# A change to a kernel

A Trainium2 kernel in raw Bass. Each change is traced through the code before it is run; then its result is given, and at the end why.

## The inputs

From the reference program:

~~~python
D_MODEL = 1024
BATCH = 1
SEQ = 256
DEPTH = 2
N_MIXERS = 2
N_NSA_LAYERS = (DEPTH + 1) // 2
N_HG_LAYERS = DEPTH // 2
EPS = 1e-6
ROPE_THETA = 10000.0
NSA_HEADS = 16
NSA_KV_GROUPS = 4
NSA_HPG = NSA_HEADS // NSA_KV_GROUPS
NSA_HEAD_DIM = D_MODEL // NSA_HEADS
NSA_Q_W = NSA_HEADS * NSA_HEAD_DIM
NSA_KV_W = NSA_KV_GROUPS * NSA_HEAD_DIM
NSA_IN = 2 * NSA_Q_W + 6 * NSA_KV_W + 3 * NSA_HEADS
CMP_BLOCK = 32
CMP_STRIDE = 16
CMP_HIDDEN = 4 * NSA_HEAD_DIM
SEL_BLOCK = 64
SEL_TOPK = 16
WINDOW = 512
NSA_QBLOCK = 128
HG_EXPAND = 128
HG_HEADS = D_MODEL // HG_EXPAND
HG_KDIM = HG_EXPAND
HG_VDIM = D_MODEL // HG_HEADS
HG_K_W = HG_HEADS * HG_KDIM
HG_V_W = HG_HEADS * HG_VDIM
HG_IN = 2 * HG_K_W + 2 * HG_V_W
HG_CHUNK = 64
kernel_name = "nsa_hgrn2_interleaved_hybrid"
_drawn_inputs = setup_inputs
def setup_inputs(seed: int = 0) -> dict:
    key = jax.random.key(seed)
    ks = jax.random.split(key, 16)
    nrm = lambda k, shape: jax.random.normal(k, shape, jnp.float32)
    w = lambda k, shape, fan_in: nrm(k, shape) * fan_in ** -0.5
    hd = NSA_HEAD_DIM
    return {
        "x": nrm(ks[0], (BATCH, SEQ, D_MODEL)),
        "norm_w": 1.0 + 0.01 * nrm(ks[1], (DEPTH, D_MODEL)),
        "nsa_w_in": w(ks[2], (N_NSA_LAYERS, D_MODEL, NSA_IN), D_MODEL),
        "nsa_pe_k": 0.02 * nrm(ks[3], (N_NSA_LAYERS, CMP_BLOCK, hd)),
        "nsa_pe_v": 0.02 * nrm(ks[4], (N_NSA_LAYERS, CMP_BLOCK, hd)),
        "nsa_wk1": w(ks[5], (N_NSA_LAYERS, CMP_BLOCK * hd, CMP_HIDDEN), CMP_BLOCK * hd),
        "nsa_wk2": w(ks[6], (N_NSA_LAYERS, CMP_HIDDEN, hd), CMP_HIDDEN),
        "nsa_wv1": w(ks[7], (N_NSA_LAYERS, CMP_BLOCK * hd, CMP_HIDDEN), CMP_BLOCK * hd),
        "nsa_wv2": w(ks[8], (N_NSA_LAYERS, CMP_HIDDEN, hd), CMP_HIDDEN),
        "nsa_w_out": w(ks[9], (N_NSA_LAYERS, NSA_Q_W, D_MODEL), NSA_Q_W),
        "hg_w_in": w(ks[10], (N_HG_LAYERS, D_MODEL, HG_IN), D_MODEL),
        "hg_lb_logits": 0.5 * nrm(ks[11], (DEPTH, HG_K_W)),
        "hg_norm": 1.0 + 0.01 * nrm(ks[12], (N_HG_LAYERS, HG_V_W)),
        "hg_w_out": w(ks[13], (N_HG_LAYERS, HG_V_W, D_MODEL), HG_V_W),
        "final_norm": 1.0 + 0.01 * nrm(ks[14], (D_MODEL,)),
    }
def setup_inputs(seed=0):
    import zlib
    import numpy as np
    out = dict(_drawn_inputs(seed))
    spreads = {}
    factors = {'norm_w': 6.819,
     'nsa_pe_k': 8.0,
     'nsa_pe_v': 32.893,
     'hg_norm': 60.462,
     'final_norm': 33.144}
    for name, (base, spread) in spreads.items():
        noise = np.random.default_rng([zlib.crc32(name.encode()), seed]).standard_normal(out[name].shape)
        drawn = base * np.exp(spread * noise) if base else spread * noise
        out[name] = __import__('jax').numpy.asarray(drawn.astype(out[name].dtype))
    for name, factor in factors.items():
        out[name] = (out[name] * factor).astype(out[name].dtype)
    return out
~~~

## The kernel

This version passes the check below. Parts that the changes do not touch are left out, as marked.

~~~python
from contextlib import ExitStack
import numpy as np
import concourse.bass as bass
from concourse import mybir
P = 128
D = 1024
S = 256
KT = D // P
TT = S // P
UW = 512
H, G, R, HD = 16, 4, 4, 64
CB, CS, NC, NP_ = 32, 16, 15, 32
CH = 256
HH = 8
EPS = 1e-6
NEG = -1e30
NQ = 4
IDLE = (5, 1)
LEVELS = [1, 2, 4, 8, 16, 32, 64]
F32 = mybir.dt.float32
FR = mybir.dt.float32r
BF16 = mybir.dt.bfloat16
U8 = mybir.dt.uint8
ALU = mybir.AluOpType
ACT = mybir.ActivationFunctionType
AX = mybir.AxisListType
NSA_Q, NSA_KC, NSA_KS, NSA_KW, NSA_GL, NSA_Z = 0, 1024, 1536, 2048, 2560, 2608
UNITS = [("nsa", NSA_KS), ("nsa", NSA_KC), ("nsa", NSA_KW), ("nsa", NSA_Q), ("nsa", NSA_Q + UW),
# ... lines 29 to 32 left out
V_V0, V_V1, V_F0, V_Q0, V_F1, V_Q1, V_Z0, V_Z1, V_O0, V_O1 = range(9, 19)
NRAW = 2
NS = 4
S_BANKS = (4, 5, 6, 3)
PT_BANKS = (7, 1)
ITEMS = [(0, gp, 2 * gp + g2, rp, None) for gp in range(2) for rp in range(2) for g2 in range(2)]
ITEMS += [(1, gp, 2 * gp + g2, rp, b) for gp in range(2) for rp in range(2) for b in range(2)
          for g2 in range(2)]
NI = len(ITEMS)
NPAIR = NI // 2
JOBS = [(i, gp) for i in range(2) for gp in range(2)]
PAIR_JOB = [JOBS.index(ITEMS[2 * m][:2]) for m in range(NPAIR)]
JOB_LAST = [max(m for m in range(NPAIR) if PAIR_JOB[m] == j) for j in range(4)]
Z_GROUPS = [("pb", u, m2) for u in (U_Z0, U_Z1) for m2 in range(2)]
Z_BANKS = (2, 3, 2, 0)
Z_LAG = 2
Z_ORDER = [(V_Z0, 0), (V_Z1, 0), (V_Z0, 1), (V_Z1, 1)]
STEPS_L = ["diag"] + LEVELS
LAST_LV = len(LEVELS)
BEFORE = (3, 2, 2, 3, 3, 2, 1)
AMONG = (12, 14, 16, 18, 20, 22)
ACT_TURNS = (6, 8, 9, 10, 12, 14, 16, 17, 18, 19, 20, 21)
def schedule():
    out = []
    def add(*step, banks=()):
        out.append((step, tuple(banks)))
    def pa(u, t, bank, slices=range(4)):
        for sl in slices:
            add("pa", u, t, sl, banks=(bank,))
    def pb(u, m2, bank, slices=range(4)):
        for sl in slices:
            add("pb", u, m2, sl, banks=(bank,))
    def stage(j):
        for half in range(2):
            add("stage", j, half, banks=(4 + half,))
# ... lines 68 to 105 left out
    def filler(n):
        for _ in range(n):
            if fill:
                step, bank = fill.pop(0)
                add(*step, banks=(bank,))
# ... lines 111 to 152 left out
    for hh, (uf, uq) in enumerate(((V_F0, V_Q0), (V_F1, V_Q1))):
        pb(uf, 0, 2)
        pb(uf, 1, 3)
        pb(uq, 0, 0)
        pb(uq, 1, 1)
    zs = [(("pa", u, t, sl), 2 * (u - V_Z0) + t) for u, t in Z_ORDER for sl in range(4)]
    for lv in range(len(STEPS_L)):
        for hh in range(2):
            for c in range(TT):
                add("lev", lv, hh, c, banks=(4 + 2 * hh + c,))
        for _ in range(2 - lv % 2):
            step, bank = zs.pop(0)
            add(*step, banks=(bank,))
    for hh in range(2):
# ... lines 167 to 170 left out
    for hh in range(2):
        add("o", 0, hh, banks=(hh,))
    for step, bank in zs:
# ... lines 174 to 176 left out
    for hh in range(2):
# ... lines 178 to 186 left out
def bank_key(step):
    if step[0] in ("pa", "pb"):
        return step[:3]
    if step[0] == "pv":
        return ("pv", PAIR_JOB[step[1]])
    return step
SCHEDULE = schedule()
def bank_uses():
    uses, filled, last = {}, [0] * 8, {}
    open_ = {}
    for n, (step, banks) in enumerate(SCHEDULE):
        for b in banks:
            key = bank_key(step)
# ... lines 200 to 207 left out
USES, LAST = bank_uses()
UNIT_FIRST, UNIT_LAST = {}, {}
for _n, (_step, _) in enumerate(SCHEDULE):
    if _step[0] in ("pa", "pb"):
        UNIT_FIRST.setdefault(_step[1], _n)
        UNIT_LAST[_step[1]] = _n
def split_places():
    places, before = ({}, {}), 0
    for u in range(2, len(UNITS)):
        free, used = UNIT_LAST[u - 2], UNIT_FIRST[u]
        for q in range(NQ):
            before = n = max(before, min(used - 1, free + SPREAD[u][q]))
            assert n < used
            places[0].setdefault(n, []).append((u, q))
            places[1].setdefault(min(used - 1, n + LAG.get(u, 2)), []).append((u, q))
    return places
FIRST_ORDER = (("w", 0), ("h", 0), ("h", 1), ("w", 1), ("h", 2), ("h", 3), ("w", 2), ("w", 3), ("h", 4), ("h", 5), ("w", 4),
               ("h", 6), ("h", 7), ("w", 5), ("w", 6), ("w", 7))
def split_count(u, kk):
    return kk + 1 if u == 0 else KT + NQ * (u - 1) + kk // 2 + 1
SPREAD = {U_KW: (3, 3, 4, 5), U_Q0: (9, 10, 11, 12), U_Q1: (5, 6, 7, 8), U_Z0: (6, 8, 10, 12),
          U_Z1: (3, 4, 9, 11), U_O0: (12, 18, 32, 39), U_O1: (32, 38, 46, 54), V_V0: (0, 0, 0, 2),
          V_V1: (0, 0, 1, 1), V_F0: (0, 0, 0, 0), V_Q0: (0, 0, 1, 3), V_F1: (0, 4, 4, 5),
          V_Q1: (1, 2, 2, 4), V_Z0: (0, 0, 2, 3), V_Z1: (3, 4, 11, 23), V_O0: (0, 3, 5, 8),
          V_O1: (4, 5, 5, 6)}
GATED_LAG = 2
LAG = {U_O0: 4, U_O1: 4}
SPLIT_HI_AT, SPLIT_LO_AT = split_places()
def program(nc, t_in, out):
    with ExitStack() as ctx:
        def sb(name, shape, dt=F32, scope=ctx):
            return scope.enter_context(nc.sbuf_tensor(name, shape, dt))
# ... lines 240 to 255 left out
        c_valid = sb("c_valid", [P, TT])
        l_mask = sb("l_mask", [P, len(LEVELS) - 1, HD], U8)
        pe_t = sb("pe_t", [P, 2, CS])
        w2 = sb("w2", [P, 2, 2, HD])
# ... lines 260 to 308 left out
        qa = sb("qa", [P, HH, S], F32, hg)
        kb = sb("kb", [P, HH, S], F32, hg)
        fg = sb("fg", [P, HH, S], F32, hg)
        ft = sb("ft", [P, HH, S], F32, hg)
        attn = sb("attn", [P, TT, HH, P], F32, hg)
        l_land = attn[:].rearrange("p t h q -> p (t h q)")[:, 0:len(LEVELS) * P].rearrange("p (l q) -> p l q", q=P)
        attx = sb("attx", [P, HH, P], F32, hg)
        v_hg = sb("v_hg", [P, TT, D], F32, hg)
# ... lines 317 to 321 left out
        bank = [ctx.enter_context(nc.psum_tensor(f"bank{b}", [P, 512], F32)) for b in range(8)]
        def sem(name):
            return ctx.enter_context(nc.semaphore(name))
# ... lines 325 to 331 left out
        levels_in = sem("levels_in")
        masks_cast = sem("masks_cast")
        attn_zero = sem("attn_zero")
        halves_set = sem("halves_set")
        wg_in = sem("wg_in")
# ... lines 337 to 383 left out
        lb_e = sem("lb_e")
        f_lin = sem("f_lin")
        k_lin = sem("k_lin")
        q_f = sem("q_f")
        qa_up = sem("qa_up")
        kb_up = sem("kb_up")
        ft_up = sem("ft_up")
        z_g = sem("z_g")
        o_sq = sem("o_sq")
# ... lines 393 to 398 left out
        def wait_full(eng, key):
            b, k = USES[key]
            eng.wait_ge(filled[b], k + 1)
        def wait_taken(eng, key):
            b, k = USES[key]
            eng.wait_ge(drained[b], k + 1)
        def taken(key):
            return drained[USES[key][0]]
        def bk(key):
            return bank[USES[key][0]]
        def wait_residual(eng, u, t):
            wait_taken(eng, ("pa", u, t))
            wait_taken(eng, ("pa", u + 1, t))
        def wait_unit_used(eng, u):
            wait_full(eng, bank_key(SCHEDULE[UNIT_LAST[u]][0]))
        def wait_pv(eng, it):
            m = it // 2
            if m == JOB_LAST[PAIR_JOB[m]]:
                wait_full(eng, ("pv", PAIR_JOB[m]))
            else:
                eng.wait_ge(pv_done, m + 1 - sum(j < m for j in JOB_LAST))
        def z_rows(group):
            return zT[:, 2 * group:2 * group + 2].rearrange("p k s -> p (k s)")
        def bc(ap, n, at):
            shape = list(ap.shape)
            return ap.unsqueeze(at).broadcast_to(shape[:at] + [n] + shape[at:])
        def level_totals(s, hh):
            hs = slice(4 * hh, 4 * hh + 4)
            if s == 1:
                return fg[:, hs]
            at = S - 2 * S // s
            return ft[:, hs, at:at + S // s]
        def later(ap, s):
            return ap.rearrange("p (b u s) -> p b u s", u=2, s=s)[:, :, 1]
        def totals(s, hh):
            return level_totals(s, hh).rearrange("p h (b u) -> p h b u", u=2)
        def scale_item(pool, it):
            pool.wait_ge(scale_d, it + 1)
            nb = 4 if ITEMS[it][0] == 0 else 2
            v = lambda ap: ap.rearrange("p (a b) -> p a b", a=nb)
            pb_ = prob[:, it % (NS + 1)]
            nc.gpsimd.tensor_tensor(v(pb_), v(pb_), bc(scl[:, it, 0:nb], 512 // nb, 2),
                                    ALU.mult).then_inc(scaled, 1)
        def split_parts(u, q):
            if u not in (U_Z0, U_Z1):
                sl = slice(2 * q, 2 * q + 2)
                return [(w_hi[:, u % 2, sl], raw[:, u % NRAW, sl], w_lo[:, u % 2, sl])]
            tile = lambda w, kk: w[:, u % 2, kk].rearrange("p (r g d) -> p r g d", r=R, d=HD)
            return [(tile(w_hi, kk), raw[:, u % NRAW, kk].rearrange("p (g r d) -> p r g d", r=R, d=HD), tile(w_lo, kk))
                    for kk in (2 * q, 2 * q + 1)]
        CONST_LOADS = [(rope_c[:], t_in["c_rope_c"]), (c_mask[:], t_in["c_mask"]),
# ... lines 450 to 453 left out
        N_CONST = len(CONST_LOADS)
        STAGE = [(U_KS, 0), (U_KS, 1), (U_KW, 0), (U_KW, 1), (U_Q0, 0), (U_Q0, 1), (U_Q1, 0), (U_Q1, 1)]
        block = ctx.enter_context(nc.Block())
        def load_w1(eng, kv):
            w = t_in["w1" + kv].rearrange("(a j d) h -> a d j h", a=2, d=HD)
            for a in range(2):
                eng.dma_start(w1[a * HD:(a + 1) * HD], w[a]).then_inc(w1_in["kv".index(kv)], 16)
        @block.sync
        def _(sp):
            sp.dma_start(x[:, 0], t_in["x"][0:P, :]).then_inc(x_in[0], 16)
            for u, (kind, col) in enumerate(UNITS):
                if u == 1:
                    sp.dma_start(rope[:], t_in["c_rope"]).then_inc(rope_in, 16)
# ... lines 467 to 498 left out
        def raw_count(u):
            return 16 * sum(4 if UNITS[m][0] == "nsa_out" else 2 for m in range(u % NRAW, u + 1, NRAW) if m >= NRAW)
        @block.tensor
        def _(pe):
            def mm(o, lhsT, rhs, start, stop):
                return nc.tensor.matmul(o, lhsT, rhs, start=start, stop=stop, skip_group_check=True)
            def parts(u, kk):
                pe.wait_ge(lo_done, split_count(u, kk))
            def act_ready(L, t, u):
                if u in (U_O0, U_O1):
                    pe.wait_ge(y_lo, 2 * t + 2)
                elif u in (V_O0, V_O1):
                    for q in range(2):
                        wait_taken(pe, ("yT", t, q))
                else:
                    for q in range(2 if L else 4):
                        wait_taken(pe, ("hT", L, t, q))
            for n, (step, banks) in enumerate(SCHEDULE):
                kind = step[0]
                key = bank_key(step)
# ... lines 519 to 550 left out
                elif kind == "pa" and step[1] == 0:
                    _, u, t, sl = step
                    two = (2 * sl, 2 * sl + 1)
                    hi = [h_hi[:, kk, t * P:(t + 1) * P] for kk in two]
                    for j, kk in enumerate(two):
                        pe.wait_ge(hi_done, split_count(u, kk))
                        pe.wait_ge(h0_hi, KT * t + kk + 1)
                        mm(ps[:], hi[j], w_hi[:, u, kk], kk == 0, False)
                    for j, kk in enumerate(two):
                        parts(u, kk)
                        mm(ps[:], hi[j], w_lo[:, u, kk], False, False)
                        wait_taken(pe, ("hT", 0, t, kk // 2))
                        m = mm(ps[:], h_lo[:, kk, t * P:(t + 1) * P], w_hi[:, u, kk], False, kk == KT - 1)
                elif kind == "pa":
# ... lines 565 to 567 left out
                    for kk in (2 * sl, 2 * sl + 1):
# ... lines 569 to 572 left out
                        m = mm(ps[:], h_lo[:, kk, t * P:(t + 1) * P], w_hi[:, u % 2, kk], False, kk == KT - 1)
                elif kind == "pb":
                    _, u, m2, sl = step
                    if m2 == 0 and sl == 0:
# ... lines 577 to 593 left out
                elif kind == "cmp1":
                    kv = step[1]
                    wait_taken(pe, ("pb", U_KC, kv))
                    pe.wait_ge(flat_zero, 1)
                    pe.wait_ge(w1_in[kv], 32)
# ... lines 599 to 648 left out
                elif kind == "s":
# ... lines 650 to 659 left out
                    if i == 0:
                        m = mm(ps[:], ident_b[:], bc(tri_b[:], 4, 1), False, True)
                    else:
                        m = mm(ps[:].rearrange("p (r k q) -> p r k q", r=2, k=2)[:, :, 1], ident_b[:], bc(tri_b[:], 2, 1), False, True)
                elif kind == "pt":
                    it = step[1]
# ... lines 666 to 668 left out
                elif kind == "pv":
# ... lines 670 to 679 left out
                    for it in pair:
# ... lines 681 to 684 left out
                        m = mm(o, v_tok[:, kt, vb, g], probs, False, last_of_bank)
                elif kind == "lev":
                    _, lv, hh, c = step
                    if lv == 0:
                        for m2 in range(2):
                            wait_taken(pe, ("pb", (V_Q0, V_Q1)[hh], m2))
                        pe.wait_ge(k_lin, hh + 1)
                    elif lv == 1:
                        pe.wait_ge(q_f, hh + 1)
                    else:
                        pe.wait_ge(qa_up, 2 * (lv - 2) + hh + 1)
                        pe.wait_ge(kb_up, 2 * (lv - 2) + hh + 1)
                    for j in range(4):
                        h = 4 * hh + j
                        if lv == LAST_LV:
                            m = mm(ps[0:HD, j * HD:(j + 1) * HD], kb[:, h, c * P:c * P + HD], qa[:, h, c * P + HD:(c + 1) * P], True, True)
                            continue
                        for e in range(2):
                            half = slice(c * P + e * HD, c * P + (e + 1) * HD)
                            rows = slice(e * HD, (e + 1) * HD)
                            if lv == 0:
                                m = mm(ps[rows, j * HD:(j + 1) * HD], kb[:, h, half], qa[:, h, half], True, True)
                            else:
                                s = LEVELS[lv - 1]
                                o = ps[rows, j * HD // 2:(j + 1) * HD // 2].rearrange("p (b s) -> p b s", s=s)
                                m = mm(o, kb[:, h, half], later(qa[:, h, half], s), True, True)
                elif kind == "cross":
                    hh = step[1]
                    lv = len(STEPS_L)
                    pe.wait_ge(qa_up, 2 * (lv - 2) + hh + 1)
                    pe.wait_ge(kb_up, 2 * (lv - 2) + hh + 1)
                    for j in range(4):
                        h = 4 * hh + j
                        m = mm(ps[:, j * P:(j + 1) * P], kb[:, h, 0:P], qa[:, h, P:2 * P], j == 0, j == 3)
                elif kind == "o":
                    _, c, hh = step
                    wait_taken(pe, ("lev", LAST_LV, hh, c))
                    pe.wait_ge(halves_set, 8)
                    if c == 1:
                        wait_taken(pe, ("cross", hh))
                    for j in range(4):
                        h = 4 * hh + j
                        o = ps[:, j * P:(j + 1) * P]
                        m = mm(o, attn[:, c, h], v_hg[:, c, h * P:(h + 1) * P], j == 0, c == 0 and j == 3)
                        if c == 1:
                            m = mm(o, attx[:, h], v_hg[:, 0, h * P:(h + 1) * P], False, j == 3)
# ... lines 731 to 740 left out
        HI_KEYS = [step for step, _ in SCHEDULE if step[0] == "yT" or step[:2] == ("hT", 1)]
        def squares(act, norm, t):
            unused = stg[:, 0].rearrange("p c q -> p (c q)") if norm == 0 else xn_1 if (norm, t) == (1, 0) else junk[:]
            nc.scalar.activation(unused, x[:, t], ACT.Square, accum_out=stat[:, norm, 0, t:t + 1]).then_inc(sumsq, 1)
            act.wait_ge(sumsq, TT * norm + t + 1)
            act.wait_ge(eps_set, 1)
            nc.scalar.activation(stat[:, norm, 1, t:t + 1], stat[:, norm, 0, t:t + 1], ACT.Sqrt,
                                 scale=1.0 / D, bias=eps_t[:]).then_inc(root, 1)
        @block.scalar
        def _(act):
            def split_hi(u, quarters=range(NQ)):
                if u >= 2:
                    wait_unit_used(act, u - 2)
                if u >= NRAW:
                    act.wait_ge(raw_in[u % NRAW], raw_count(u))
                for q in quarters:
                    if u == 1:
                        act.wait_ge(second_in[q // 2], 16)
                    for dst, src, _ in split_parts(u, q):
                        m = nc.scalar.activation(dst, src, ACT.Copy)
                    m.then_inc(hi_done, 1)
            def h0_hi_part(t, kk):
                wait_full(act, ("hT", 0, t, kk // 2))
                ps = bk(("hT", 0, t, kk // 2))
                nc.scalar.activation(h_hi[:, kk, t * P:(t + 1) * P], ps[:, kk % 2 * P:(kk % 2 + 1) * P], ACT.Copy,
                                     scale=g_cols[:, kk:kk + 1]).then_inc(h0_hi, 1)
# ... lines 767 to 770 left out
            wait_taken(act, ("gc",))
            for n, (step, _) in enumerate(SCHEDULE):
                kind, key = step[0], bank_key(step)
                if LAST.get(key) == n:
# ... lines 775 to 796 left out
                    elif kind == "pa" and step[1] in (U_KS, U_KW, U_Q0, U_Q1):
# ... lines 798 to 801 left out
                        if step[1] in (U_KS, U_KW):
                            nc.scalar.activation(stg[:, j % 2, 0:4].rearrange("p g (u d) -> p g u d", u=2),
                                                 bc(rp[:, 2, 0:G * HD].rearrange("p (g d) -> p g d", d=HD), 2, 2), ACT.Copy).then_inc(r_hi, 1)
                        else:
                            nc.scalar.activation(stg[:, j % 2, :, 0:HD], rp[:, 2].rearrange("p (h d) -> p h d", d=HD), ACT.Copy).then_inc(r_hi, 1)
# ... lines 807 to 860 left out
                    elif kind == "s":
# ... lines 862 to 871 left out
                        m.then_inc(taken(key), 1)
                    elif kind == "pb" and step[1] in (U_Z0, U_Z1):
                        group = Z_GROUPS.index(key)
                        act.wait_ge(z_scaled, group + 1)
                        nc.scalar.activation(ps[:], z_rows(group), ACT.Tanh, scale=0.5).then_inc(z_tanh, 1)
                    elif kind == "pa" and step[1] in (V_V0, V_V1):
                        u, t = step[1], step[2]
                        wait_full(act, key)
                        nc.scalar.activation(v_hg[:, t, (u - V_V0) * UW:(u - V_V0 + 1) * UW], ps[:], ACT.Copy).then_inc(taken(key), 1)
                    elif kind == "pb" and step[1] in (V_F0, V_F1, V_Q0, V_Q1):
                        u, m2 = step[1], step[2]
                        is_f = u in (V_F0, V_F1)
                        h0 = 4 * (u in (V_F1, V_Q1)) + 2 * m2
                        wait_full(act, key)
                        nc.scalar.activation((fg if is_f else qa)[:, h0:h0 + 2], ps[:].rearrange("p (k s) -> p k s", k=2),
                                             ACT.Sigmoid if is_f else ACT.Silu).then_inc(taken(key), 1)
                    elif kind == "pa" and step[1] in (V_Z0, V_Z1):
                        u, t = step[1], step[2]
                        wait_full(act, key)
                        nc.scalar.activation(z_hg[:, t, (u - V_Z0) * UW:(u - V_Z0 + 1) * UW], ps[:], ACT.Silu).then_inc(taken(key), 1)
                    elif kind == "lev" and step[1] == LAST_LV - 1:
                        _, lv, hh, c = step
                        wait_taken(act, key)
                        act.wait_ge(attn_zero, 1)
                        for e in range(2):
                            rows = slice(e * HD, (e + 1) * HD)
                            nc.scalar.activation(attn[rows, c, 4 * hh:4 * hh + 4, rows], attd[rows, c, 4 * hh:4 * hh + 4],
                                                 ACT.Copy).then_inc(halves_set, 1)
                    elif kind == "o":
# ... lines 901 to 908 left out
                    elif kind == "pv":
# ... lines 910 to 912 left out
                        nc.scalar.activation(h_hi[half], zT[half], ACT.Copy).then_inc(y_hi, 1)
                    if key == ("pb", U_KC, 1):
                        act.wait_ge(wg_in, 16)
                        nc.scalar.activation(wg_hi[:], wg[:], ACT.Copy).then_inc(wg_hi_d, 1)
                        act.wait_ge(const_in, 16 * N_CONST)
                        nc.scalar.activation(tri_b[:], tri, ACT.Copy).then_inc(idents, 1)
                    if key == ("pb", V_F0, 0):
                        act.wait_ge(levels_in, 16)
                        for e in range(2):
                            rows = slice(e * HD, (e + 1) * HD)
                            nc.scalar.activation(l_mask[rows], l_land[rows, 0:len(LEVELS) - 1, rows], ACT.Copy).then_inc(masks_cast, 1)
                    if key == ("pa", U_O1, 0):
                        wait_residual(act, U_O0, 0)
# ... lines 926 to 948 left out
        def _(dve):
            steps = [0]
            def step_(ins):
                ins.then_inc(vec_step, 1)
                steps[0] += 1
            def settled():
                dve.wait_ge(vec_step, steps[0])
            V = nc.vector
            def split_lo(u, quarters=range(NQ)):
                for q in quarters:
                    dve.wait_ge(hi_done, split_count(u, 2 * q))
                    for hi, src, lo in split_parts(u, q):
                        m = V.tensor_tensor(lo, src, hi.bitcast(F32), ALU.subtract)
                    m.then_inc(lo_done, 1)
            def gated_lo(job):
                i, gp = JOBS[job]
                half = (slice(None), slice(4 * gp, 4 * gp + 4), slice(i * P, (i + 1) * P))
                dve.wait_ge(y_hi, job + 1)
                V.tensor_tensor(h_lo[half], zT[half], h_hi[half].bitcast(F32), ALU.subtract).then_inc(y_lo, 1)
            def norm(nrm, t, dst, g_n, sig):
                dve.wait_ge(root, TT * nrm + t + 1)
                V.reciprocal(stat[:, nrm, 2, t:t + 1], stat[:, nrm, 1, t:t + 1]).then_inc(rstd, 1)
                dve.wait_ge(rstd, TT * nrm + t + 1)
                dve.wait_ge(g_in[g_n], 16)
                V.scalar_tensor_tensor(dst, x[:, t], stat[:, nrm, 2, t:t + 1], g_row[:], ALU.mult, ALU.mult).then_inc(sig, 1)
# ... lines 974 to 995 left out
            def h0_lo_part(t, kk):
                hk = ("hT", 0, t, kk // 2)
                dve.wait_ge(h0_hi, KT * t + kk // 2 * 2 + 2)
                part = (slice(None), kk, slice(t * P, (t + 1) * P))
                m = V.scalar_tensor_tensor(h_lo[part], bk(hk)[:, kk % 2 * P:(kk % 2 + 1) * P], g_cols[:, kk:kk + 1],
                                           h_hi[part].bitcast(F32), ALU.mult, ALU.subtract)
                if kk % 2:
                    m.then_inc(taken(hk), 1)
            def rstd_diag(t):
                dve.wait_ge(root, t + 1)
                V.reciprocal(stat[:, 0, 2, t:t + 1], stat[:, 0, 1, t:t + 1]).then_inc(rstd, 1)
                dve.wait_ge(rstd, t + 1)
                dve.wait_ge(ident_in, 16)
                V.tensor_scalar(diag[:, t], ident[:], stat[:, 0, 2, t:t + 1], None, ALU.mult).then_inc(diag_set, 1)
            for n, (step, _) in enumerate(SCHEDULE):
                kind, key = step[0], bank_key(step)
                if LAST.get(key) == n:
# ... lines 1013 to 1030 left out
                    elif kind == "yT" or (kind == "hT" and step[1] == 1):
                        t, q = (step[2], step[3]) if kind == "hT" else (step[1], step[2])
                        dve.wait_ge(taken_hi, HI_KEYS.index(step) + 1)
                        hs = (slice(None), slice(4 * q, 4 * q + 4), slice(t * P, (t + 1) * P))
                        V.tensor_tensor(h_lo[hs], ps[:].rearrange("p (k s) -> p k s", k=4), h_hi[hs].bitcast(F32),
                                        ALU.subtract).then_inc(taken(key), 1)
                    elif kind == "pa" and step[1] in (U_KS, U_KW, U_Q0, U_Q1):
# ... lines 1038 to 1053 left out
                        dve.wait_ge(rstd, t + 1)
                        V.scalar_tensor_tensor(a, xin, rs, bc(co, nh, 1), ALU.mult, ALU.mult)
                        V.scalar_tensor_tensor(b_[:, :, 0:hf], xin[:, :, hf:HD], rs, bc(si[:, 0:hf], nh, 1), ALU.mult, ALU.mult)
                        if is_k:
                            V.scalar_tensor_tensor(b_[:, :, hf:HD], xin[:, :, 0:hf], rs, bc(si[:, hf:HD], nh, 1), ALU.mult,
                                                   ALU.mult).then_inc(r_ab, 1)
                            V.tensor_scalar(v_tok[:, t, (U_KS, U_KW).index(u)].rearrange("p g d -> p (g d)"), ps[:, G * HD:UW],
                                            rs, None, ALU.mult).then_inc(taken(key), 1)
                        else:
                            V.scalar_tensor_tensor(b_[:, :, hf:HD], xin[:, :, 0:hf], rs, bc(si[:, hf:HD], nh, 1), ALU.mult,
                                                   ALU.mult).then_inc(taken(key), 1)
                    elif key[0:2] == ("pb", U_KC):
                        kv = step[2]
                        wait_full(dve, key)
# ... lines 1068 to 1070 left out
                        both = ps[:].rearrange("p (j s) -> p j s", j=2)
                        V.tensor_tensor(both, both, bc(rs_row, 2, 1), ALU.mult).then_inc(kc_scaled, 1)
                        dve.wait_ge(kc_scaled, kv + 1)
                        for g in range(G):
                            src = ps[(g % 2) * HD:(g % 2 + 1) * HD, (g // 2) * S:(g // 2 + 1) * S].rearrange("p (n j) -> p j n", j=CS)
                            V.tensor_tensor(flat[0:HD, kv, :, g], src, bc(pe_t[0:HD, kv], CS, 2), ALU.add)
                            m = V.tensor_tensor(flat[HD:P, kv, :, g, 0:NC], src[:, :, 1:CS], bc(pe_t[HD:P, kv], NC, 2), ALU.add)
                        m.then_inc(taken(key), 1)
                        if kv == 1:
# ... lines 1080 to 1082 left out
                            settled()
                            V.tensor_tensor(lb[:, 1:3], lbl[:], bc(lb[:, 0], 2, 1), ALU.subtract).then_inc(lb_v, 1)
                    elif kind == "gl":
                        wait_full(dve, key)
                        V.tensor_tensor(ps[0:48, 0:S], ps[0:48, 0:S], rs_row[0:48], ALU.mult).then_inc(gl_scaled, 1)
                    elif kind == "pb" and step[1] in (U_Z0, U_Z1):
                        wait_full(dve, key)
                        both = lambda ap: ap.rearrange("p (j s) -> p j s", j=2)
                        V.tensor_tensor(both(z_rows(Z_GROUPS.index(key))), both(ps[:]), bc(rs_row, 2, 1), ALU.mult).then_inc(z_scaled, 1)
                    elif kind == "cmp2" and step[1] == 0:
                        wait_full(dve, key)
# ... lines 1094 to 1102 left out
                        lo2 = kcs[:, 1].rearrange("p (u d) -> p u d", u=2)
                        step_(V.tensor_copy(hi2, bc(kcr[:, 2], 2, 1)))
                        settled()
                        V.tensor_tensor(lo2, bc(kcr[:, 2], 2, 1), hi2.bitcast(F32), ALU.subtract).then_inc(kc_v, 1)
                    elif kind == "cmp2":
                        dve.wait_ge(zeros, 3)
# ... lines 1109 to 1113 left out
                    elif kind == "glT":
                        wait_taken(dve, key)
                        gc = gate[:].rearrange("p t (h b) -> p t h b", b=3)[:, :, :, 0]
                        V.tensor_tensor(gc, gc, bc(c_valid[:], H, 2), ALU.mult).then_inc(gate_v, 1)
                    elif kind == "scT":
                        i = step[1]
                        sc = s_c[:, i].rearrange("p (a n) -> p a n", n=NP_)
                        wait_full(dve, key)
                        V.tensor_tensor(sc, ps[:].rearrange("p (a n) -> p a n", n=NP_), bc(c_mask[:, i], H, 1), ALU.add).then_inc(taken(key), 1)
                        wait_taken(dve, key)
                        step_(V.tensor_reduce(cst[:, i, 0], sc, AX.X, ALU.max, negate=True))
                        settled()
                        V.tensor_tensor(sc, sc, bc(cst[:, i, 0], NP_, 2), ALU.add).then_inc(cmp_v, 1)
                        dve.wait_ge(cmp_exp, i + 1)
                        step_(V.tensor_reduce(cst[:, i, 1], sc, AX.X, ALU.add))
# ... lines 1129 to 1135 left out
                        settled()
                        V.tensor_tensor(sc, sc, bc(cst[:, i, 0], NP_, 2), ALU.mult).then_inc(cmp_scaled, 1)
                    elif kind == "s":
                        it = step[1]
# ... lines 1140 to 1145 left out
                    elif kind == "pt":
                        it = step[1]
                        if it == NI - NS:
                            item_scale(NI - 1)
                        if it not in ACT_TURNS:
                            if it >= 4:
                                wait_pv(dve, it - 4)
                            wait_full(dve, key)
                            V.tensor_copy(prob_t[:, it % 4], ps[:]).then_inc(taken(key), 1)
                    elif kind == "pv":
                        job = key[1]
                        i, gp = JOBS[job]
                        half = (slice(None), slice(4 * gp, 4 * gp + 4), slice(i * P, (i + 1) * P))
                        wait_full(dve, key)
                        for zk in Z_GROUPS[2 * gp:2 * gp + 2]:
                            wait_taken(dve, zk)
                        V.scalar_tensor_tensor(zT[half], ps[:].rearrange("p (k s) -> p k s", k=4), 0.5, zT[half], ALU.mult,
                                               ALU.mult).then_inc(taken(key), 1)
                        if job == 3:
                            gated_lo(job)
                    elif kind == "pa" and step[1] in (U_O0, U_O1, V_O0, V_O1):
                        u, t = step[1], step[2]
                        c = (u - (U_O0 if u <= U_O1 else V_O0)) * UW
                        wait_full(dve, key)
                        V.tensor_tensor(x[:, t, c:c + UW], x[:, t, c:c + UW], ps[:], ALU.add).then_inc(taken(key), 1)
                        if u in (V_O0, V_O1):
                            wait_taken(dve, key)
                            dve.wait_ge(g_in[3], 16)
                            V.tensor_tensor(y_hg[:, t, c:c + UW], x[:, t, c:c + UW], g_row[:, c:c + UW], ALU.mult).then_inc(x_g, 1)
                        if u == V_O1:
                            dve.wait_ge(root, TT * 2 + t + 1)
                            V.reciprocal(stat[:, 2, 2, t:t + 1], stat[:, 2, 1, t:t + 1]).then_inc(rstd, 1)
                            dve.wait_ge(rstd, TT * 2 + t + 1)
                            dve.wait_ge(x_g, 2 * t + 2)
                            for half in (y_hg[:, t, 0:UW], y_hg[:, t, UW:D]):
                                V.tensor_scalar(half, half, stat[:, 2, 2, t:t + 1], None, ALU.mult).then_inc(done_row, 1)
                    elif kind == "pb" and step[1] in (V_F0, V_F1) and step[2] == 1:
                        hh = int(step[1] == V_F1)
                        for m2 in range(2):
                            wait_taken(dve, ("pb", step[1], m2))
                        for h in range(4 * hh, 4 * hh + 4):
                            m = V.tensor_scalar(fg[:, h], fg[:, h], lb[:, 5, h:h + 1], lb[:, 4, h:h + 1], ALU.mult, ALU.add)
                        m.then_inc(f_lin, 1)
                        dve.wait_ge(f_lin, hh + 1)
                        V.tensor_scalar(kb[:, 4 * hh:4 * hh + 4], fg[:, 4 * hh:4 * hh + 4], -1.0, 1.0, ALU.mult, ALU.add).then_inc(k_lin, 1)
                    elif kind == "lev":
                        _, lv, hh, c = step
                        hs4 = slice(4 * hh, 4 * hh + 4)
                        dst = attd[:, c, hs4]
                        wait_full(dve, key)
                        if lv == 0:
                            V.tensor_tensor(dst, ps[:, 0:4 * HD].rearrange("p (h t) -> p h t", h=4), bc(fold[:], 4, 1),
                                            ALU.mult).then_inc(taken(key), 1)
                        elif lv == LAST_LV:
                            dve.wait_ge(masks_cast, 2)
                            s = LEVELS[lv - 1]
                            V.tensor_copy(attn[0:HD, c, hs4, HD:P], ps[0:HD, 0:4 * HD].rearrange("p (h t) -> p h t", h=4)).then_inc(taken(key), 1)
                        else:
                            s = LEVELS[lv - 1]
                            dve.wait_ge(masks_cast, 2)
                            cut = lambda ap: ap.rearrange("p h (b u s) -> p h b u s", u=2, s=s)[:, :, :, 1]
                            src = ps[:, 0:2 * HD].rearrange("p (h b s) -> p h b s", h=4, s=s)
                            V.copy_predicated(cut(dst), cut(bc(l_mask[:, lv - 1], 4, 1)), src).then_inc(taken(key), 1)
                        if c == 1:
                            hs = slice(4 * hh, 4 * hh + 4)
                            if lv == 0:
                                V.tensor_tensor(qa[:, hs], qa[:, hs], fg[:, hs], ALU.mult).then_inc(q_f, 1)
                            else:
                                half = qa[:, hs].rearrange("p h (b u s) -> p h b u s", u=2, s=s)[:, :, :, 1]
                                if lv == 1:
                                    dve.wait_ge(q_f, hh + 1)
                                else:
                                    dve.wait_ge(qa_up, 2 * (lv - 2) + hh + 1)
                                    dve.wait_ge(ft_up, 7 * hh + lv - 1)
                                V.tensor_tensor(half, half, bc(totals(s, hh)[:, :, :, 0], s, 3), ALU.mult).then_inc(qa_up, 1)
                    elif kind == "cross":
                        hh = step[1]
                        wait_full(dve, key)
                        V.tensor_copy(attx[:, 4 * hh:4 * hh + 4], ps[:].rearrange("p (h t) -> p h t", h=4)).then_inc(taken(key), 1)
                    elif kind == "o":
                        _, c, hh = step
                        o = 2 * c + hh
                        ys = y_hg[:, c, hh * UW:(hh + 1) * UW]
                        sq = fg[:].rearrange("p h s -> p (h s)")[:, o * 512:(o + 1) * 512]
                        dve.wait_ge(o_sq, o + 1)
                        V.tensor_reduce(ostat[:, c, 0, 4 * hh:4 * hh + 4], sq.rearrange("p (h v) -> p h v", h=4), AX.X, ALU.add).then_inc(o_sum, 1)
                        dve.wait_ge(z_g, Z_ORDER.index((V_Z0 + hh, c)) + 1)
                        V.tensor_tensor(ys, ps[:], z_hg[:, c, hh * UW:(hh + 1) * UW], ALU.mult).then_inc(taken(key), 1)
                        if hh == 1:
                            dve.wait_ge(o_root, c + 1)
                            V.reciprocal(ostat[:, c, 2], ostat[:, c, 1]).then_inc(o_rstd, 1)
                            dve.wait_ge(o_rstd, c + 1)
                            for half in range(2):
                                wait_taken(dve, ("o", c, half))
                                y4 = y_hg[:, c, half * UW:(half + 1) * UW].rearrange("p (h v) -> p h v", h=4)
                                V.tensor_tensor(y4, y4, bc(ostat[:, c, 2, 4 * half:4 * half + 4], P, 2), ALU.mult).then_inc(o_norm, 1)
                    if key == ("pa", V_V1, 1):
                        dve.wait_ge(lb_e, 1)
                        for ins in (lambda: V.tensor_tensor(lb[:, 0], lb[:, 1], lb[:, 2], ALU.add),
                                    lambda: V.reciprocal(lb[:, 3], lb[:, 0]),
                                    lambda: V.tensor_tensor(lb[:, 1:3], lb[:, 1:3], bc(lb[:, 3], 2, 1), ALU.mult),
                                    lambda: V.tensor_tensor(lb[:, 3], lb[:, 1], lb[:, 2], ALU.add),
                                    lambda: V.tensor_tensor(lb[:, 4], lb[:, 3], lb[:, 1], ALU.subtract),
                                    lambda: V.tensor_scalar(lb[:, 5], lb[:, 4], -1.0, 1.0, ALU.mult, ALU.add)):
                            step_(ins())
                            settled()
                    if key == ("pa", U_O1, 0):
                        norm(1, 0, xn_1, 2, normed)
                    if key == ("pa", U_O1, 1):
                        norm(1, 1, y_hg[:, 1], 2, normed)
                for job in range(3):
                    if n == LAST[("pv", job)] + GATED_LAG:
                        gated_lo(job)
                for group, zk in enumerate(Z_GROUPS):
                    if n == LAST[zk] + Z_LAG:
                        dve.wait_ge(z_tanh, group + 1)
                        V.scalar_tensor_tensor(z_rows(group), bk(zk)[:], 1.0, z_rows(group), ALU.add, ALU.mult).then_inc(taken(zk), 1)
                for u, q in SPLIT_LO_AT.get(n, []):
                    split_lo(u, [q])
        @block.gpsimd
        def _(pool):
            GP = nc.gpsimd
            row = lambda ap: ap.unsqueeze(0).broadcast_to([P, D])
            GP.memset(hidT[:], 0.0).then_inc(zeros, 1)
            GP.memset(kc_pad[:].bitcast(F32), 0.0).then_inc(zeros, 1)
            GP.memset(vc_bd[:], 0.0).then_inc(zeros, 1)
            for n, (step, _) in enumerate(SCHEDULE):
                kind, key = step[0], bank_key(step)
                if LAST.get(key) == n:
                    if kind == "pa" and step[1] in (U_KS, U_KW, U_Q0, U_Q1):
                        u, t = step[1], step[2]
                        j = STAGE.index((u, t))
                        is_k = u in (U_KS, U_KW)
                        w = (G if is_k else 8) * HD
                        if is_k:
                            pool.wait_ge(r_ab, j + 1)
                        else:
                            wait_taken(pool, key)
                        if j:
                            pool.wait_ge(r_lo, j)
                        GP.tensor_tensor(rp[:, 2, 0:w], rp[:, 0, 0:w], rp[:, 1, 0:w], ALU.add).then_inc(r_sum, 1)
                        pool.wait_ge(r_hi, j + 1)
                        if is_k:
                            v = lambda ap: ap.rearrange("p g (u d) -> p g u d", u=2)
                            GP.tensor_tensor(v(stg[:, j % 2, 4:8]), bc(rp[:, 2, 0:w].rearrange("p (g d) -> p g d", d=HD), 2, 2),
                                             v(stg[:, j % 2, 0:4]).bitcast(F32), ALU.subtract).then_inc(r_lo, 1)
                        else:
                            GP.tensor_tensor(stg[:, j % 2, :, HD:P], rp[:, 2].rearrange("p (h d) -> p h d", d=HD),
                                             stg[:, j % 2, :, 0:HD].bitcast(F32), ALU.subtract).then_inc(r_lo, 1)
                    elif kind == "pt":
                        it = step[1]
                        if it == 0:
                            for first in range(NS):
                                scale_item(pool, first)
                        if it + NS < NI:
                            scale_item(pool, it + NS)
                        if it + NS == NI - 1:
                            pool.wait_ge(z_scaled, 4)
                            pool.dma_start(g_row[:], row(t_in["norm_w"][1])).then_inc(g_in[2], 16)
                    elif kind == "pb" and step[1] in (V_F0, V_F1) and step[2] == 1:
                        hh = int(step[1] == V_F1)
                        if hh == 1:
                            pool.wait_ge(masks_cast, 2)
                            GP.memset(attn[:, :, :, 0:HD], 0.0).then_inc(attn_zero, 1)
                        pool.wait_ge(f_lin, hh + 1)
                        for lv, s in enumerate(LEVELS):
                            if lv:
                                pool.wait_ge(ft_up, 7 * hh + lv)
                            tt = totals(s, hh)
                            GP.tensor_tensor(level_totals(2 * s, hh), tt[:, :, :, 0], tt[:, :, :, 1], ALU.mult).then_inc(ft_up, 1)
                    elif kind == "lev" and step[1] >= 1 and step[3] == 1:
                        _, lv, hh, c = step
                        s = LEVELS[lv - 1]
                        wait_full(pool, key)
                        if lv == 1:
                            pool.wait_ge(k_lin, hh + 1)
                            pool.wait_ge(f_lin, hh + 1)
                        else:
                            pool.wait_ge(kb_up, 2 * (lv - 2) + hh + 1)
                            pool.wait_ge(ft_up, 7 * hh + lv - 1)
                        half = kb[:, 4 * hh:4 * hh + 4].rearrange("p h (b u s) -> p h b u s", u=2, s=s)[:, :, :, 0]
                        GP.tensor_tensor(half, half, bc(totals(s, hh)[:, :, :, 1], s, 3), ALU.mult).then_inc(kb_up, 1)
                    elif kind == "pa" and step[1] in (V_Z0, V_Z1):
                        u, t = step[1], step[2]
                        wait_taken(pool, key)
                        pool.wait_ge(g_in[1], 16)
                        zs = z_hg[:, t, (u - V_Z0) * UW:(u - V_Z0 + 1) * UW]
                        GP.tensor_tensor(zs, zs, g_row[:, (u - V_Z0) * UW:(u - V_Z0 + 1) * UW], ALU.mult).then_inc(z_g, 1)
                        if u == V_Z1 and t == 1:
                            pool.wait_ge(z_g, 4)
                            pool.dma_start(g_row[:], row(t_in["final_norm"])).then_inc(g_in[3], 16)
                    if key == ("hT", 1, 1, 1):
                        wait_full(pool, key)
                        pool.wait_ge(normed, TT)
                        pool.dma_start(l_land, t_in["c_levels"]).then_inc(levels_in, 16)
                        pool.dma_start(g_row[:], row(t_in["hg_norm"])).then_inc(g_in[1], 16)
def shape_constants():
    f = np.float32
    half = HD // 2
    inv = (f(10000.0) ** (-np.arange(half, dtype=f) / f(half))).astype(f)
    def table(pos, scale):
        ang = pos.astype(f)[:, None] * inv[None, :]
        co, si = np.cos(ang), np.sin(ang)
        return np.concatenate([co, co], 1) * f(scale), np.concatenate([-si, si], 1) * f(scale)
    pos = np.arange(S)
    q, k = table(pos, HD ** -0.5), table(pos, 1.0)
    rope = np.stack([q[0], q[1], k[0], k[1]]).astype(f)
    rope = rope.reshape(4, TT, P, HD).transpose(2, 0, 1, 3)
    end = np.arange(NP_) * CS + CB - 1
    c = table(end, 1.0)
    rope_c = np.tile(np.stack(c, 1), (G, 1, 1)).astype(f)
    seen = (end[None, :] <= pos[:, None]) & (np.arange(NP_) < NC)[None, :]
    c_mask = np.where(seen, 0.0, NEG).astype(f).reshape(TT, P, NP_).transpose(1, 0, 2)
    c_valid = seen.any(1).astype(f).reshape(TT, P).T
    a = np.arange(P)
    tri = np.where(a[None, :] <= a[:, None], 0.0, NEG).astype(f)
    lm = np.stack([(a[:, None] // (2 * s) == a[None, :] // (2 * s)) & (a[:, None] // s % 2 == 0) & (a[None, :] // s % 2 == 1)
                   for s in LEVELS], 1).astype(f)
    return {"c_ident": np.eye(P, dtype=f), "c_rope": rope, "c_rope_c": rope_c, "c_mask": c_mask, "c_valid": c_valid,
            "c_tri": tri, "c_levels": lm}
def kernel(x, norm_w, nsa_w_in, nsa_pe_k, nsa_pe_v, nsa_wk1, nsa_wk2, nsa_wv1, nsa_wv2, nsa_w_out,
           hg_w_in, hg_lb_logits, hg_norm, hg_w_out, final_norm):
    import concourse.bacc as bacc
    from concourse.bass_utils import run_bass_kernel_spmd
    lay = np.ascontiguousarray
    pe_of = lambda pe: np.asarray(pe)[0].reshape(2, CS, HD).transpose(0, 2, 1).reshape(P, CS)
    arrays = {
# ... lines 1373 to 1382 left out
    t_in = {k[3:]: nc.dram_tensor(k, v.shape, mybir.dt.from_np(v.dtype), kind="ExternalInput").ap() for k, v in arrays.items()}
    t_in["ident"] = t_in["c_ident"]
    out = nc.dram_tensor("out", (S, D), F32, kind="ExternalOutput").ap()
# ... lines 1386 to 1389 left out
~~~

## The check

Each version is built for the chip and then run in the instruction-level simulator with its race detector on. The run must end, and the outputs must be finite and agree with the reference within bounds. A version can fail by a data race, a semaphore race, a deadlock, NaN or inf, wrong values, a read of memory that it has not written, or a refusal by the build. The simulator fills memory that was never written with NaN and refuses most reads of bytes that still belong to an earlier tile.

## Change 1, to the kernel above

~~~diff
--- before.py
+++ after.py
@@ -1188,6 +1188,11 @@
                         m.then_inc(f_lin, 1)
                         dve.wait_ge(f_lin, hh + 1)
                         V.tensor_scalar(kb[:, 4 * hh:4 * hh + 4], fg[:, 4 * hh:4 * hh + 4], -1.0, 1.0, ALU.mult, ALU.add).then_inc(k_lin, 1)
+                        for lv, s in enumerate(LEVELS):
+                            if lv:
+                                dve.wait_ge(ft_up, 7 * hh + lv)
+                            tt = totals(s, hh)
+                            V.tensor_tensor(level_totals(2 * s, hh), tt[:, :, :, 0], tt[:, :, :, 1], ALU.mult).then_inc(ft_up, 1)
                     elif kind == "lev":
                         _, lv, hh, c = step
                         hs4 = slice(4 * hh, 4 * hh + 4)
@@ -1218,6 +1223,12 @@
                                     dve.wait_ge(qa_up, 2 * (lv - 2) + hh + 1)
                                     dve.wait_ge(ft_up, 7 * hh + lv - 1)
                                 V.tensor_tensor(half, half, bc(totals(s, hh)[:, :, :, 0], s, 3), ALU.mult).then_inc(qa_up, 1)
+                                if lv == 1:
+                                    dve.wait_ge(k_lin, hh + 1)
+                                else:
+                                    dve.wait_ge(kb_up, 2 * (lv - 2) + hh + 1)
+                                early = kb[:, hs].rearrange("p h (b u s) -> p h b u s", u=2, s=s)[:, :, :, 0]
+                                V.tensor_tensor(early, early, bc(totals(s, hh)[:, :, :, 1], s, 3), ALU.mult).then_inc(kb_up, 1)
                     elif kind == "cross":
                         hh = step[1]
                         wait_full(dve, key)
@@ -1302,29 +1313,6 @@
                         if it + NS == NI - 1:
                             pool.wait_ge(z_scaled, 4)
                             pool.dma_start(g_row[:], row(t_in["norm_w"][1])).then_inc(g_in[2], 16)
-                    elif kind == "pb" and step[1] in (V_F0, V_F1) and step[2] == 1:
-                        hh = int(step[1] == V_F1)
-                        if hh == 1:
-                            pool.wait_ge(masks_cast, 2)
-                            GP.memset(attn[:, :, :, 0:HD], 0.0).then_inc(attn_zero, 1)
-                        pool.wait_ge(f_lin, hh + 1)
-                        for lv, s in enumerate(LEVELS):
-                            if lv:
-                                pool.wait_ge(ft_up, 7 * hh + lv)
-                            tt = totals(s, hh)
-                            GP.tensor_tensor(level_totals(2 * s, hh), tt[:, :, :, 0], tt[:, :, :, 1], ALU.mult).then_inc(ft_up, 1)
-                    elif kind == "lev" and step[1] >= 1 and step[3] == 1:
-                        _, lv, hh, c = step
-                        s = LEVELS[lv - 1]
-                        wait_full(pool, key)
-                        if lv == 1:
-                            pool.wait_ge(k_lin, hh + 1)
-                            pool.wait_ge(f_lin, hh + 1)
-                        else:
-                            pool.wait_ge(kb_up, 2 * (lv - 2) + hh + 1)
-                            pool.wait_ge(ft_up, 7 * hh + lv - 1)
-                        half = kb[:, 4 * hh:4 * hh + 4].rearrange("p h (b u s) -> p h b u s", u=2, s=s)[:, :, :, 0]
-                        GP.tensor_tensor(half, half, bc(totals(s, hh)[:, :, :, 1], s, 3), ALU.mult).then_inc(kb_up, 1)
                     elif kind == "pa" and step[1] in (V_Z0, V_Z1):
                         u, t = step[1], step[2]
                         wait_taken(pool, key)
~~~

### Trace

1. The hunks in order.
   - Hunk 1 (vector, under `("pb", V_F0/V_F1, 1)`): adds seven `V.tensor_tensor` products from `totals(s, hh)` into `level_totals(2 * s, hh)`. They touch `fg`, `ft` and `ft_up`.
   - Hunk 2 (vector, under `lev`, `c == 1`, `lv >= 1`): adds waits on `k_lin` or `kb_up` and a multiply of the early halves of `kb`, which increments `kb_up`.
   - Hunk 3 (gpsimd): removes the `pb` branch and the `lev` branch. The `pb` branch held a `masks_cast` wait, a memset of `attn[:, :, :, 0:HD]` that incremented `attn_zero`, an `f_lin` wait and the ft chain. The `lev` branch held `wait_full`, waits on `k_lin`, `f_lin`, `kb_up` and `ft_up`, and the `kb` multiply.

2. Hunk 1, ft chain: is each input settled, given that the Trainium skill says a same-engine read after write on the Vector engine needs a semaphore?
   - hh=0, lv=0, s=1: `totals` reads `fg[:, 0:4]`. The line `dve.wait_ge(f_lin, hh + 1)` stands above it. The result goes to `level_totals(2)`, where at = 256-256 = 0, so ft[0:128].
   - lv=1: waits `ft_up >= 1`, reads ft[0:128], writes at = 256-128 = 128, so ft[128:192].
   - lv=3: waits 3, reads s=8 at 256-64 = 192 (192:224), writes 224:240.
   - lv=6: waits 6, reads s=64 at 256-8 = 248 (248:252), writes s=128 at 252:254. This is inside 256.
   - hh=1: counts run 8 to 14, with waits `7 + lv`.
   Each read follows a wait on the product that wrote it, and vector instructions run in FIFO order. The f32 SBUF operands are legal on this engine.

3. Could increments of `ft_up` from two engines mix? The pool loop is deleted, so the printed incrementer is the vector loop alone. The final hh=0 count is 7, and hh=1 starts at 8 on the same queue. There is no mixing.

4. Hunk 2, `kb` multiply: could it overwrite `kb` while the PE still reads it?
   - The deleted pool branch had `wait_full(pool, key)` with c=1. The vector branch runs `wait_full(dve, key)` before any of its lv cases, with the same key.
   - The PE issues c=0 before c=1, and matmuls complete in program order, so both reads of `kb` are over. That line covers the write-after-read.

5. Hunk 2, waits by hand, with the `kb_up` order (lv1,hh0)=1, (lv1,hh1)=2.
   - lv=1, hh=0: waits `k_lin >= 1`, given by the vector engine earlier. The totals for s=1 are in `fg`, settled by `f_lin`.
   - lv=2, hh=0: waits `kb_up >= 1`. The totals for s=2 are covered by `ft_up >= 1` in the qa part just above.
   - lv=4, hh=1: waits `kb_up >= 2*2+1+1 = 6`. Six were given through lv=3, hh=1.
   - lv=7, hh=1: waits `kb_up >= 12`, then gives 14. `s` is 64, set in the `LAST_LV` branch.
   - `cross` waits 2*6+hh+1 = 13 and 14, which match.
   No self-wait exceeds what the vector engine has already issued, and the PE counts are unchanged.

6. Later reuse of `fg` for squares (`sq` in `o`): the Activation writes lie in unprinted lines. The moved reads of `fg` precede the vector's `kb_up` increments, which the PE awaits before the next level, so moving them opens nothing in the printed lines.

7. Hunk 3: what did the removed `pb` block supply besides the chain?
   - The `f_lin` wait exists on the vector side.
   - The `masks_cast >= 2` wait guarded the memset against Activation still reading `l_land`, which aliases `attn`. The memset has gone with it. The remaining vector write to `attn` at `LAST_LV` has its own `dve.wait_ge(masks_cast, 2)`.
   - The memset and its `.then_inc(attn_zero, 1)` appear nowhere among the added lines.

8. Who awaits `attn_zero`? In the scalar block, under `kind == "lev" and step[1] == LAST_LV - 1`, stands `act.wait_ge(attn_zero, 1)`. LAST_LV is 7 and STEPS_L has 8 entries, so lv=6 is scheduled for hh=0,1 and c=0,1 and the branch is reached. The threshold is 1.

9. Could another increment exist?
   - The gpsimd block is printed whole, and after removal it holds no `attn_zero`.
   - The vector, scalar and sync blocks have omitted lines, which cannot be read. However, the passing version waits for 1 so that the pool memset is finished before Activation writes `attn[rows, c, ..., rows]`. A second unordered increment would let that wait pass early, and nothing printed hints at one. The semaphore is declared once for this memset.
   So the value stays at 0.

10. Follow the wait.
    - Activation at (lev, 6, 0, 0) passes `wait_taken`, then blocks on `attn_zero >= 1` for ever. None of the eight `halves_set` increments (four branches, two each) happens.
    - The vector engine can go on through lv=6 and lv=7, since the level banks are drained by it.
    - The PE reaches `o` for c=0 and blocks at `pe.wait_ge(halves_set, 8)`.
    - The vector engine then blocks at `o` on `o_sq` or the bank. The output rows follow from V_O0/V_O1, which need `yT` and hence `o`. Nothing ends.

11. Would wrong data show before that? Without the memset, `attn` columns 0:HD in rows HD:P would keep land-mask bytes or an earlier tensor's bytes. Their only printed reader is the `o` matmul, which sits behind the `halves_set` wait that never passes. So no value fault is met first.

12. Weighing. The moved arithmetic is sound in counts, ranges and ordering. The certain fault is the lost increment of `attn_zero`, met by Activation at the first level-6 step on every schedule. The possible stale `attn` bytes rank below it, because their reader is never reached. The forecast is a hang.

Verdict before the run: it deadlocks (chance of passing: 3 in 100).

### Result

The version deadlocked.

~~~text
DeadlockException: Deadlock detected!
simulate(): machine quiescent with 30 timeline(s) still parked — deadlock:
  core 0 I-128: parked on SemWait { wait: SyncWait { sync_type: semaphore, id: 196, ant_name: Some("done_row"), wait_mode: sem_ge_imm, wait_value: Some(1), wait_reg: None }, receive_overhead_ns: 0 }
  core 0 I-2854: parked on SemWait { wait: SyncWait { sync_type: semaphore, id: 117, ant_name: Some("halves_set"), wait_mode: sem_ge_imm, wait_value: Some(8), wait_reg: None }, receive_overhead_ns: 29 }
  core 0 I-3652: parked on SemWait { wait: SyncWait { sync_type: semaphore, id: 116, ant_name: Some("attn_zero"), wait_mode: sem_ge_imm, wait_value: Some(1), wait_reg: None }, receive_overhead_ns: 8 }
  core 0 I-4535: parked on SemWait { wait: SyncWait { sync_type: semaphore, id: 123, ant_name: Some("hi_done"), wait_mode: sem_ge_imm, wait_value: Some(73), wait_reg: None }, receive_overhead_ns: 7 }
[cut]
~~~

## Trying a fix

Steps 8 to 10 found it: `attn_zero` at 1 parks Activation, and `halves_set` at 8 parks the PE. `hi_done` at 73 is `split_count` of V_O0, quarter 0: the vector engine stops in `split_lo`, behind the same Activation. Repair: the `masks_cast`-guarded memset, back on gpsimd.

~~~diff
--- before.py
+++ after.py
@@ -1314,4 +1314,7 @@
                             pool.wait_ge(z_scaled, 4)
                             pool.dma_start(g_row[:], row(t_in["norm_w"][1])).then_inc(g_in[2], 16)
+                    elif key == ("pb", V_F1, 1):
+                        pool.wait_ge(masks_cast, 2)
+                        GP.memset(attn[:, :, :, 0:HD], 0.0).then_inc(attn_zero, 1)
                     elif kind == "pa" and step[1] in (V_Z0, V_Z1):
                         u, t = step[1], step[2]
~~~

The memset runs once, after both mask casts have read `l_land`, and its increment meets the threshold of 1 before Activation copies into `attn`; the zeros the `o` matmul reads return too. The moved products stay on the vector engine. The memset no longer follows a gpsimd `f_lin` wait, so an unprinted alias of `attn` could race, but `masks_cast` already follows the layer's first `V_F0` bank. That risk looks small. Chance of passing: 90 in 100.

The patched version passed the check.

The run confirms that the restored memset and its increment end the deadlock, and that no race with `attn` shows where the `f_lin` wait is gone; a chip run was not made. The patch cures the fault: the wait gets its real producer and the `o` matmul its zeros. The moved products stay on the vector engine, so only the removal of the unrelated Pool memset, with its wait and increment, is taken back. No other printed place needs the same mending.

## Why change 1 failed

The deciding rule comes from the code: a wait for a count needs an instruction that gives it. Before the change, the Pool memset of `attn[:, :, :, 0:HD]` gave that count, and its `masks_cast` wait kept it behind the casts from `l_land`, which shares some of those bytes.

A chip would hang too (not run): the Trainium skill's page on debugging hangs lists unsatisfiable semaphore waits as a cause.

The trace in hindsight. Steps 7 to 10 decided it. One statement in step 10 is false: "The vector engine then blocks at `o` on `o_sq` or the bank". It blocks before that, in `split_lo` for `V_O0`.

Step 9 rested partly on left-out lines, inferring that no other increment of `attn_zero` exists; the parked wait settles this. The moved product chain and `kb` multiply, closed in steps 2 to 5, stand unchanged in the patched version. The stale `attn` bytes of step 11 are absent there, since the memset is back.

To carry over. When a branch is removed because its arithmetic moved to another engine, list every instruction and `then_inc` in that branch, and match each semaphore with the waits that remain. Here a memset that had nothing to do with the moved products was the only source of `attn_zero`.
